# A change to a kernel

A Trainium2 kernel in Tile. Each change is traced through the code before it is run; then its result is given, and at the end why.

## The inputs

From the reference program:

~~~python
D_MODEL = 1024
BATCH = 1
SEQ = 256
DEPTH = 2
N_A = (DEPTH + 1) // 2
N_B = DEPTH // 2
HEAD_DIM = 64
A_GROUPS = 3
A_HEADS_PER_GROUP = 5
A_HEADS = A_GROUPS * A_HEADS_PER_GROUP
A_WIDTH = A_HEADS * HEAD_DIM
DILATED_PATTERNS = ((128, 1), (512, 4), (2048, 16))
QUERY_BLOCK = 128
ROT_DIM = HEAD_DIM // 4
ROPE_THETA = 500000.0
NEG_INF = -1e30
CHUNK = 128
GMLP_HALF = 2 * D_MODEL
GMLP_GROUPS = 8
N_EXPERT_GROUPS = 4
EXPERTS_PER_GROUP = 4
N_EXPERTS = N_EXPERT_GROUPS * EXPERTS_PER_GROUP
TOP_K_INNER = 2
D_EXPERT = 256
EPS = 1e-6
kernel_name = "hybrid_dilated_attn_gmlp_hmoe_encoder"
_drawn_inputs = setup_inputs
def setup_inputs(seed: int = 0) -> dict:
    key = jax.random.key(seed)
    ks = jax.random.split(key, 24)
    f32 = jnp.float32
    def nrm(k, shape, fan_in, s=1.0):
        return jax.random.normal(k, shape, f32) * (s * fan_in ** -0.5)
    def gain(k, shape):
        return 1.0 + 0.02 * jax.random.normal(k, shape, f32)
    D = D_MODEL
    return {
        "x": jax.random.normal(ks[0], (BATCH, SEQ, D), f32),
        "c": jax.random.normal(ks[1], (BATCH, D), f32),
        "norm_mix": gain(ks[2], (DEPTH, D)),
        "norm_ffn": gain(ks[3], (DEPTH, D)),
        "w_ada": nrm(ks[4], (DEPTH, D, 6 * D), D, 0.5),
        "b_ada": 0.01 * jax.random.normal(ks[5], (DEPTH, 6 * D), f32),
        "a_w_qkv": nrm(ks[6], (N_A, D, 3 * A_WIDTH), D),
        "a_w_o": nrm(ks[7], (N_A, A_WIDTH, D), A_WIDTH),
        "b_w_in": nrm(ks[8], (N_B, D, 2 * GMLP_HALF), D),
        "b_v_gain": gain(ks[9], (N_B, GMLP_HALF)),
        "b_w_s": nrm(ks[10], (N_B, GMLP_GROUPS, CHUNK, CHUNK), CHUNK),
        "b_b_s": 1.0 + 0.01 * jax.random.normal(ks[11], (N_B, GMLP_GROUPS, CHUNK), f32),
        "b_w_o": nrm(ks[12], (N_B, GMLP_HALF, D), GMLP_HALF),
        "r_w_group": nrm(ks[13], (DEPTH, D, N_EXPERT_GROUPS), D),
        "r_b_group": 0.01 * jax.random.normal(ks[14], (DEPTH, N_EXPERT_GROUPS), f32),
        "r_w_expert": nrm(ks[15], (DEPTH, N_EXPERT_GROUPS, D, EXPERTS_PER_GROUP), D),
        "r_b_expert": 0.01 * jax.random.normal(ks[16], (DEPTH, N_EXPERT_GROUPS, EXPERTS_PER_GROUP), f32),
        "e_w_gate": nrm(ks[17], (DEPTH, N_EXPERTS, D, D_EXPERT), D),
        "e_w_up": nrm(ks[18], (DEPTH, N_EXPERTS, D, D_EXPERT), D),
        "e_w_down": nrm(ks[19], (DEPTH, N_EXPERTS, D_EXPERT, D), D_EXPERT),
        "final_norm": gain(ks[20], (D,)),
    }
def setup_inputs(seed=0):
    import zlib
    import numpy as np
    out = dict(_drawn_inputs(seed))
    spreads = {}
    factors = {'norm_mix': 4.728,
     'norm_ffn': 3.771,
     'b_ada': 2.864,
     'b_v_gain': 8.0,
     'b_b_s': 8.0,
     'r_b_group': 5.013,
     'r_b_expert': 8.0,
     'final_norm': 2.951}
    for name, (base, spread) in spreads.items():
        noise = np.random.default_rng([zlib.crc32(name.encode()), seed]).standard_normal(out[name].shape)
        drawn = base * np.exp(spread * noise) if base else spread * noise
        out[name] = __import__('jax').numpy.asarray(drawn.astype(out[name].dtype))
    for name, factor in factors.items():
        out[name] = (out[name] * factor).astype(out[name].dtype)
    return out
~~~

## The kernel

This version passes the check below. Parts that the changes do not touch are left out, as marked.

~~~python
from contextlib import ExitStack
import concourse.bass as bass
import concourse.tile as tile
from concourse import mybir
from concourse._compat import with_exitstack
F32 = mybir.dt.float32
F32R = mybir.dt.float32r
BF16 = mybir.dt.bfloat16
I32 = mybir.dt.int32
U32 = mybir.dt.uint32
AF = mybir.ActivationFunctionType
OP = mybir.AluOpType
AX = mybir.AxisListType
PSUM = bass.MemoryType.PSUM
P = 128
D = 1024
T = 256
DC = D // P
NB = T // P
NH = 15
HD = 64
NE = 16
CAP = 32
SL = 2 * CAP
NEG = -1e30
EPS = 1e-6
W8, W4, K1 = 18, 8, 8
W2 = 8
F_Y = (4, 0, 0, 0)
RG = 0
I_LN = 1
W3 = 2
QA = 1
A_B = ((3, 0, 0, 0), (0, 0, 0, 0))
A_C = (1, 4, 6)
LB = 0
A_G = (1, 2, 1, 1, 1)
A_J = (1, 2, 3, 4, 5, 6, 7)
A_V, A_S, A_O = (3, 4, 6, 7), (0, 1, 1, 1, 1, 1, 1, 1, 1, 1, 1, 1, 1), (0, 0, 0, 1, 1, 1, 1, 1)
A_E = ((0, 0, 0, 0, 0, 0, 0, 0), (0, 0, 0, 0, 0, 0, 0, 0))
ON_PE = (tuple(range(12, 24)), tuple(range(0, 8)))
C_ID, C_IOTA, C_I16, C_G16, C_COS, C_SIN, C_FOLD, C_N = 0, 128, 160, 176, 192, 208, 224, 256
K_B, K_NORM, K_VG, K_C, K_S, K_N = 0, 96, 128, 144, 152, 160
@with_exitstack
def encoder(ctx: ExitStack, tc: tile.TileContext, a: dict, out: bass.AP, dbg=None):
    nc = tc.nc
    ctx.enter_context(tc.manual_schedule())
    const = ctx.enter_context(tc.tile_pool(name="const", bufs=1))
    w8 = ctx.enter_context(tc.tile_pool(name="w8", bufs=W8))
    w4 = ctx.enter_context(tc.tile_pool(name="w4", bufs=W4))
    k1 = ctx.enter_context(tc.tile_pool(name="k1", bufs=K1))
    sm = ctx.enter_context(tc.tile_pool(name="sm", bufs=3))
    ps = ctx.enter_context(tc.tile_pool(name="ps", bufs=1, space=PSUM))
    def big(name, shape=(P, 2048), dt=F32):
        return w8.tile(list(shape), dt, name=name, tag="w8")
    def mid(name, shape=(P, D), dt=F32):
        return w4.tile(list(shape), dt, name=name, tag="w4")
    def small(name, shape=(P, T), dt=F32):
        return k1.tile(list(shape), dt, name=name, tag="k1")
    def warm(n):
        p = bank("warm")
        for _ in range(n):
            mm(p, zeros.to_broadcast([P, P]), zeros.to_broadcast([P, 512]), start=True, stop=True)
    def load(name, src, shape=(P, 2048)):
        t = big(name, shape)
        nc.sync.dma_start(t, src)
        return t
    def bank(name, shape=(P, 512)):
        return ps.tile(list(shape), F32, name=name, tag="b", bufs=4)
    def bank2(name, shape=(P, 1024)):
        return ps.tile(list(shape), F32, name=name, tag="s", bufs=2)
    mm = nc.tensor.matmul
    V, S, G = nc.vector, nc.scalar, nc.gpsimd
    def rows(src, n):
        return bass.AP(tensor=src.tensor, offset=src.offset, ap=[[0, P], [1, n]])
    X = [const.tile([P, D], F32, name=f"X{b}") for b in range(NB)]
    cact = const.tile([P, D], F32, name="cact")
    cz = const.tile([P, DC, 37], F32, name="cz")
    G.memset(cz, 0.0)
    cst = const.tile([P, C_N], F32, name="cst")
    cols = const.tile([P, K_N], F32, name="cols")
    nc.sync.dma_start(cols, a["cols"])
    nc.sync.dma_start(cst, a["cst"][:, 0:C_N])
    trif = small("trif", (P, P))
    nc.sync.dma_start(trif, a["cst"][:, C_N:C_N + P])
    for b in range(NB):
        nc.sync.dma_start(X[b], a["x"][b * P:(b + 1) * P, :])
    rb = const.tile([P, 48], F32, name="rb")
    ident = cst[:, C_ID:C_ID + P]
    iota = cst[:, C_IOTA:C_IOTA + CAP]
    junk = const.tile([P, 512], BF16, name="junk")
    nhalf = const.tile([P, 1], F32, name="nhalf")
    G.memset(nhalf, -0.5)
    tri = const.tile([P, P], BF16, name="tri")
    G.tensor_copy(tri, trif)
    ones = const.tile([P, 1], BF16, name="ones")
    G.memset(ones, 1.0)
    zeros = const.tile([P, 1], BF16, name="zeros")
    G.memset(zeros, 0.0)
    sg = [const.tile([P, NB, 2, SL], F32, name=f"sg{i}") for i in range(2)]
    for t in sg:
        G.memset(t, 0.0)
    sx = const.tile([P, NB, 2, SL], F32R, name="sx")
    G.memset(sx.bitcast(F32), 0.0)
    modc = [const.tile([P, 48], F32, name=f"modc{l}") for l in range(2)]
    GS = {}
    FN, fin = [], []
    ada_next = [0]
    gt = {}
    def ada_cols(l, i):
        if i < 8:
            return (i, 8 + i)
        if i < 12:
            return (16 + 2 * (i - 8), 17 + 2 * (i - 8))
        if i < 20:
            return (24 + i - 12, 32 + i - 12)
        return (40 + 2 * (i - 20), 41 + 2 * (i - 20))
    def gains(l, f, j0, j1):
        if (l, f) not in GS:
            GS[l, f] = (const.tile([P, DC], F32, name=f"G{l}{f}"), const.tile([P, DC], F32, name=f"B{l}{f}"))
        g, b = GS[l, f]
        sh, sc = (24, 32) if f else (0, 8)
        kb = K_B + 48 * l
        kn = K_NORM + 16 * l + 8 * f
        for j in [slice(j0, j1)]:
            o = lambda base: slice(base + j0, base + j1)
            V.tensor_tensor(g[:, j], modc[l][:, o(sc)], cols[:, o(kb + sc)], op=OP.add)
            V.scalar_tensor_tensor(g[:, j], g[:, j], 1.0, cols[:, o(kn)], op0=OP.add, op1=OP.mult)
            V.tensor_tensor(b[:, j], modc[l][:, o(sh)], cols[:, o(kb + sh)], op=OP.add)
    def row_gate(l, f):
        ada_upto(24 * l + (24 if f else 12))
        c0 = 40 if f else 16
        col = sm.tile([P, DC], F32, name="gcol")
        V.tensor_tensor(col, modc[l][:, c0:c0 + 8], cols[:, K_B + 48 * l + c0:K_B + 48 * l + c0 + 8], op=OP.add)
        g = mid("gt")
        row_of(g, col)
        gt[l, f] = g
    def row_of(out, col):
        for h in range(2):
            p = bank("pgt", (P, 4, P))
            for j in range(4):
                nc.tensor.transpose(p[:, j, :], col[:, 4 * h + j:4 * h + j + 1].to_broadcast([P, P]), ident)
            S.activation(out[:, h * 512:(h + 1) * 512], p.rearrange("p a b -> p (a b)"), AF.Copy)
    ada_wait = []
    def ada_load(n):
        for _ in range(n):
            l, i = divmod(ada_next[0], 24)
            ada_next[0] += 1
            ada_wait.append((l, i, load("wada", a["w_ada"][l, i])))
    def ada(n, ahead=0):
        for _ in range(n):
            if not ada_wait:
                ada_load(1)
            l, i, w = ada_wait.pop(0)
            if i in ON_PE[l]:
                ada_mm(l, i, w)
            else:
                ada_tile(l, i, w)
                if i == 19:
                    gains(l, 1, 0, 8)
        if ahead > len(ada_wait):
            ada_load(ahead - len(ada_wait))
# ... lines 163 to 176 left out
    def ada_close():
        while rows_done:
            l, r0, n, t = rows_done.pop(0)
            p = bank("pcol", (P, 4, n))
            for q in range(4):
                mm(p[:, q, :], t[:, q * P:(q + 1) * P], cst[:, C_FOLD:C_FOLD + n], start=True, stop=True)
            V.tensor_copy(modc[l][:, 4 * r0:4 * (r0 + n)].rearrange("p (r q) -> p q r", q=4), p)
            gains(l, 0 if r0 == 0 else 1, 0, 8)
    def ada_tile(l, i, w):
        for h, c in enumerate(ada_cols(l, i)):
            V.scalar_tensor_tensor(w[:, h * D:(h + 1) * D], w[:, h * D:(h + 1) * D], 1.0, cact, op0=OP.mult, op1=OP.mult,
                                   accum_out=modc[l][:, c:c + 1])
    def ada_upto(n):
        while ada_next[0] - len(ada_wait) < n:
            ada(1)
        ada_close()
    def square(src, n, ss):
        S.activation(junk, src[:, n * 512:(n + 1) * 512], AF.Square, scale=1.0 / 32.0,
                     accum_out=ss[:, n:n + 1])
    def rstd(ss):
        V.scalar_tensor_tensor(ss[:, 2:3], ss[:, 0:1], EPS, ss[:, 1:2], op0=OP.add, op1=OP.add)
        r = sm.tile([P, 1], F32, name="rstd")
        G.tensor_tensor(r, ss[:, 2:3], nhalf, op=OP.pow)
        return r
    def sums():
        return [sm.tile([P, 3], F32, name="ss") for b in range(NB)]
    def turn_x(xT, b, h, eng):
        p = bank("ptr", (P, 4, P))
        for j in range(4):
            nc.tensor.transpose(p[:, j, :], X[b][:, (4 * h + j) * P:(4 * h + j + 1) * P], ident)
        o = xT[:, 4 * h:4 * h + 4, b * P:(b + 1) * P]
        if eng is S:
            S.activation(o, p, AF.Copy)
        else:
            eng.tensor_copy(o, p)
    def turn_all(squares=True):
        xT = big("xT", (P, DC, T))
        for h in range(2):
            for b in range(NB):
                turn_x(xT, b, h, V if h == squares else S)
                if squares and h == 0:
                    square(X[b], 1, fin[b])
        return xT, [rstd(fin[b]) for b in range(NB)]
    def row_scale(rs):
        p = bank("prs", (P, T))
        for b in range(NB):
            nc.tensor.transpose(p[:, b * P:(b + 1) * P], rs[b].to_broadcast([P, P]), ident)
        r = small("rsr")
        V.tensor_copy(r, p)
        return r
    def natural(x):
        return x.rearrange("p (m r) -> p r m", r=2)
    def parity(x):
        return x.rearrange("p (r m) -> p r m", r=2)
    def modulate(l, j, xT, rsr, hx, w, n, done=None):
        g, bb = GS[l, 0]
        t = small("hj")
# ... lines 234 to 248 left out
    def split(w, n, m=P):
        hi, lo = mid("whi", dt=F32R), mid("wlo", dt=F32R)
        S.activation(hi[:m, :n], w, AF.Copy)
        V.tensor_tensor(lo[:m, :n], w, hi[:m, :n].bitcast(F32), op=OP.subtract)
        return hi, lo
    def residual(y, g, b, n):
        sl = slice(n * 512, (n + 1) * 512)
        t = mid("rt", (P, 512))
        V.tensor_tensor(t, y[:, sl], g[:, sl], op=OP.mult)
        V.tensor_tensor(X[b][:, sl], X[b][:, sl], t, op=OP.add)
        if (b, n) == (0, 0):
            fin[:] = sums()
        if n == 0:
            square(X[b], n, fin[b])
    RT = {}
    def router_load(l):
        RT[l] = small("wr", (P, DC, 32))
        nc.sync.dma_start(RT[l], a["w_r"][l])
    def router_prep(l):
        ada_upto(24 * l + 20)
        g, bb = GS[l, 1]
        wr = RT[l]
        wg = const.tile([P, DC, 32], F32, name="wg", tag="wg", bufs=1)
        V.tensor_tensor(wg, wr, g[:, :, None].to_broadcast([P, DC, 32]), op=OP.mult)
        p = bank("plb", (P, 24))
        for k in range(DC):
            mm(p, bb[:, k:k + 1].to_broadcast([P, P]), wr[:, k, 0:24], start=(k == 0), stop=(k == 7))
        lb = sm.tile([P, 24], F32, name="lb", bufs=1)
        V.tensor_tensor(lb, p, rb[:, 24 * l:24 * l + 24], op=OP.add)
        RT[l] = (wg, lb)
    def three(x, w):
        return ((x[0], w[0]), (x[1], w[0]), (x[0], w[1]))
    WTS = {}
    def weights(l, p, part):
        w = WTS.setdefault((l, p), {})
        if part not in w and p < 8:
            w[part] = True
            if part < 2:
                for e in range(2):
                    w[e, part] = load("wgu", a["e_gu"][l, 2 * p + e, part])
            else:
                for e in range(2):
                    w[2, e] = load("wdn", a["e_dn"][l, 2 * p + e], (P, 2, D))
    def attention():
        csil = sm.tile([P, DC], F32, name="csil", bufs=1)
# ... lines 294 to 312 left out
        def acc(b, n):
            return pq[b, n][:, :480] if n < 2 else pk[b][:, (n - 2) * 512:(n - 2) * 512 + 480]
        def project(o, j, w):
            for b in range(NB):
                for i, (x_, w_) in enumerate(three(hx, w)):
                    for n in range(2):
                        mm(o(b, n), x_[:, j, b * P:(b + 1) * P], w_[:, n * 480:(n + 1) * 480],
                           start=(j == 0 and i == 0), stop=(j == 7 and i == 2))
# ... lines 321 to 334 left out
        QK = [big("QK", (P, 30, HD)) for b in range(NB)]
# ... lines 336 to 344 left out
        VV = big("VV", (P, NB, 960))
        QT = [big("QT", (P, 8, T)) for _ in range(2)]
        def rope(b):
            r1, r2 = QK[b][:, :, 0:8], QK[b][:, :, 8:16]
            cos = cst[:, None, C_COS + 8 * b:C_COS + 8 * b + 8].to_broadcast([P, 30, 8])
            sin = cst[:, None, C_SIN + 8 * b:C_SIN + 8 * b + 8].to_broadcast([P, 30, 8])
            t = mid("rope", (P, 4, 30, 8))
            V.tensor_tensor(t[:, 0], r1, cos, op=OP.mult)
            V.tensor_tensor(t[:, 1], r2, sin, op=OP.mult)
            V.tensor_tensor(t[:, 2], r2, cos, op=OP.mult)
            V.tensor_tensor(t[:, 3], r1, sin, op=OP.mult)
            V.tensor_tensor(r1, t[:, 0], t[:, 1], op=OP.subtract)
            V.tensor_tensor(r2, t[:, 2], t[:, 3], op=OP.add)
        def turn_qk(b, u):
            p = bank2("pT", (P, 8, P))
            for c in range(8):
                w = P if c < 7 else HD
                src = QK[b].rearrange("p h d -> p (h d)")[:, u * 960 + c * P:u * 960 + c * P + w]
                nc.tensor.transpose(p[:w, c, :], src, ident)
            sl = slice(b * P, (b + 1) * P)
            S.activation(QT[u][:, 0:7, sl], p[:, 0:7, :], AF.Copy)
            V.tensor_copy(QT[u][:HD, 7, sl], p[:HD, 7, :])
        pav, PT, prob, tot = {}, {}, {}, {}
        mask = []
        def score(s):
            h, qb = divmod(s, 2)
            p = bank2("pS")
            own = slice(qb * P, (qb + 1) * P)
            for g, (c0, keys) in enumerate(((128, slice(0, T)), (512, own), (384, own))):
                i = 3 * h + g
                r = slice((i % 2) * HD, (i % 2) * HD + HD)
                mm(p[:, c0:c0 + keys.stop - keys.start], QT[0][r, i // 2, own], QT[1][r, i // 2, keys],
                   start=True, stop=True)
            return p
        def soften(s, p):
            e = mid("prob", (P, 512))
            mn = sm.tile([P, 1], F32, name="mn")
            V.tensor_tensor_reduce(e, p[:, 128:640], mask[0][:, s % 2, :], -0.125, -NEG, OP.add, OP.min, mn)
            tot[s] = sm.tile([P, 1], F32, name="tot")
            S.activation(e, e, AF.Exp, bias=mn, scale=-1.0, accum_out=tot[s])
            prob[s] = e
        def normalise(s):
            ri = sm.tile([P, 1], F32, name="ri")
            V.reciprocal(ri, tot.pop(s))
            V.tensor_scalar_mul(prob[s], prob[s], ri)
        def turn(s):
            h, qb = divmod(s, 2)
            if qb == 0:
                PT[h] = PT[h - 1] if h % 2 else big("PT", (P, 2, 4, T))
            e = prob.pop(s)
            p = bank("pP", (P, 4, P))
            for c in range(4):
                nc.tensor.transpose(p[:, c, :], e[:, c * P:(c + 1) * P], ident)
            S.activation(PT[h][:, h % 2, :, qb * P:(qb + 1) * P], p, AF.Copy)
# ... lines 399 to 448 left out
        def load_wo(i):
            if i < 3:
                wo[i] = load("wo", a["w_o"][2 * i * P:(2 * i + 2) * P, :].rearrange("(k p) d -> p k d", p=P), (P, 2, D))
            else:
                wo[i] = big("wo", (P, 2, D))
                nc.sync.dma_start(wo[i][:, 0, :], a["w_o"][6 * P:7 * P, :])
                nc.sync.dma_start(wo[i][:HD, 1, :], a["w_o"][7 * P:7 * P + HD, :])
        def split_wo(c):
            m = P if c < 7 else HD
            return split(wo[c // 2][:m, c % 2, :], D, m)
        y, ws = [], {}
        def project_out(c):
            m = P if c < 7 else HD
            for d in (c, c + 1, c + 2):
                if d < 8 and d not in ws:
                    if d % 2 == 0 and d // 2 not in wo:
                        load_wo(d // 2)
                    ws[d] = split_wo(d)
            if c < 6:
                for b in range(NB):
                    proj_out(y, b, ox, ws[c], c, m, c == 0, False)
# ... lines 470 to 507 left out
        for n in range(2):
            for b in range(NB):
                for c in (6, 7):
                    proj_out(y, b, ox, ws[c], c, P if c < 7 else HD, False, c == 7, (n,))
                residual(y[b], gt[0, 0], b, n)
    def proj_out(y, b, x, w, c, m, first, last, ns=(0, 1)):
        for i, (x_, w_) in enumerate(three(x, w)):
            for n in ns:
                mm(y[b][:, n * 512:(n + 1) * 512], x_[:m, c, b * P:(b + 1) * P], w_[:m, n * 512:(n + 1) * 512],
                   start=(first and i == 0), stop=(last and i == 2))
    IN, INS = {}, {}
    def in_load(j):
        if j not in IN:
            IN[j] = load("win", a["w_in"][j])
    def in_split(j, u):
        if (j, u) not in INS:
            INS[j, u] = split(IN[j][:, u * D:(u + 1) * D], D)
        return INS[j, u]
    def gating():
# ... lines 527 to 532 left out
        def acc(b, n):
            return pq[b, n] if n < 2 else pk[b][:, (n - 2) * 512:(n - 1) * 512]
        win, ws = {}, {}
        def fetch_load(t):
            if t < 8 and t not in win:
                win[t] = load("win", a["w_in"][8 + t])
        def fetch(i):
            if i < 16:
                t = i // 2
                fetch_load(t)
                ws[i] = split(win[t][:, (i % 2) * D:(i % 2 + 1) * D], D)
        wo, wos = {}, {}
        def fetch_o(c):
            if c < 16:
                if c % 2 == 0:
                    wo[c // 2] = load("bwo", a["b_wo"][c // 2], (P, 2, D))
                wos[c] = split(wo[c // 2][:, c % 2, :], D)
# ... lines 550 to 568 left out
        st = [sm.tile([P, 4, 6], F32, name="bst") for b in range(NB)]
# ... lines 570 to 575 left out
        def layer_norm():
            mv = [sm.tile([P, 2], F32, name="bmv") for b in range(NB)]
            r = [sm.tile([P, 2], F32, name="lrs") for b in range(NB)]
            for b in range(NB):
                V.bn_aggr(mv[b], st[b].rearrange("p a b -> p (a b)"))
                V.tensor_scalar_add(r[b][:, 0:1], mv[b][:, 1:2], EPS)
                G.tensor_tensor(r[b][:, 1:2], r[b][:, 0:1], nhalf, op=OP.pow)
            for b in range(NB):
                V.tensor_scalar(vv[b], vv[b], mv[b][:, 0:1], r[b][:, 1:2], op0=OP.subtract, op1=OP.mult)
# ... lines 585 to 590 left out
        held = []
        def gate_split():
            while held:
                c, tf = held.pop(0)
                hi = gx[0][c // 8][:, c % 8, :]
                S.activation(hi, tf, AF.Copy)
                V.tensor_tensor(gx[1][c // 8][:, c % 8, :], tf, hi.bitcast(F32), op=OP.subtract)
        def gate_chunk(c):
            gate_split()
            p = bank("pvs", (P, T))
            for b in range(NB):
                mm(p[:, b * P:(b + 1) * P], vv[b][:, c * P:(c + 1) * P], wsb[:, c // 2, :], start=True, stop=True)
            t = small("gch", (P, NB, P))
            V.scalar_tensor_tensor(t, p.rearrange("p (b q) -> p b q", b=NB), cols[:, K_VG + c:K_VG + c + 1],
                                   bsb[:, c // 2:c // 2 + 1, :].to_broadcast([P, NB, P]), op0=OP.mult, op1=OP.add)
            tf = t.rearrange("p b q -> p (b q)")
            V.tensor_tensor(tf, tf, uT[c // 4][:, c % 4, :], op=OP.mult)
            held.append((c, tf))
# ... lines 609 to 633 left out
        for c in range(16):
# ... lines 635 to 643 left out
            if c in A_C:
                ada(min(1, 48 + len(ada_wait) - ada_next[0]))
            if c == 9:
                row_gate(1, 0)
# ... lines 648 to 658 left out
    def experts(l):
# ... lines 660 to 678 left out
        L = sm.tile([P, NB, 24], F32, name="L", bufs=1)
# ... lines 680 to 684 left out
        def fill(k):
            for _ in range(k):
                b, n = fills.pop(0)
                sl = slice(n * 512, (n + 1) * 512)
                mm(y[b][:, sl], ident, X[b][:, sl], start=True, stop=False, skip_group_check=True)
        def gate_at(i):
            if l == 1 and RG == i:
                row_gate(l, 1)
# ... lines 693 to 696 left out
        m8 = sm.tile([P, 2, NB, 8], F32, name="m8", bufs=1)
        i8 = sm.tile([P, 2, NB, 8], U32, name="i8", bufs=1)
# ... lines 699 to 704 left out
        ls = sm.tile([P, NB, NE], F32, name="ls", bufs=1)
# ... lines 706 to 711 left out
        oh = sm.tile([P, 2, NB, NE], F32, name="oh", bufs=1)
        for k in range(2):
            V.tensor_tensor(oh[:, k], i16, i8[:, 1, :, k:k + 1].to_broadcast([P, NB, NE]), op=OP.is_equal)
        a16 = sm.tile([P, NB, NE], BF16, name="a16", bufs=1)
        V.tensor_tensor(a16, oh[:, 0], oh[:, 1], op=OP.add)
        pr = bank("pr", (P, NB, NE))
        for b in range(NB):
            mm(pr[:, b, :], tri, a16[:, b, :], start=True, stop=True)
        pc = bank("pc", (P, NB, NE))
        mm(pc, ones.to_broadcast([P, P]), a16, start=True, stop=True)
        fill(F_Y[1])
        gate_at(1)
        warm(W3)
        rk = sm.tile([P, NB, NE], F32, name="rk", bufs=1)
        V.tensor_tensor(rk, pr, a16, op=OP.mult)
        sel = mid("sel", (P, NB, NE, CAP), F32R)
        for h in range(2):
            for b in range(NB):
                es = slice(8 * h, 8 * h + 8)
                V.tensor_tensor(sel[:, b, es, :], iota[:, None, :].to_broadcast([P, 8, CAP]),
                                rk[:, b, es, None].to_broadcast([P, 8, CAP]), op=OP.is_equal)
        mb = sm.tile([P, NB, 8], F32, name="mb", bufs=1)
        V.tensor_reduce(mb, pc.rearrange("p b (q e) -> p b q e", e=2), axis=AX.X, op=OP.max)
        z = sm.tile([P, NB, 5], F32, name="z", bufs=1)
        V.tensor_tensor(z[:, :, 0:4], L[:, :, 0:4], m8[:, 0, :, 0:1].to_broadcast([P, NB, 4]), op=OP.subtract)
        V.tensor_tensor(z[:, :, 4:5], m8[:, 1, :, 1:2], m8[:, 1, :, 0:1], op=OP.subtract)
        S.activation(z, z, AF.Exp)
        dn = sm.tile([P, 2, NB], F32, name="dn", bufs=1)
        V.tensor_reduce(dn[:, 0, :], z[:, :, 0:4], axis=AX.X, op=OP.add)
        V.tensor_scalar_add(dn[:, 1, :], z[:, :, 4], 1.0)
        V.reciprocal(dn, dn)
        V.tensor_tensor(dn[:, 0, :], dn[:, 0, :], dn[:, 1, :], op=OP.mult)
        V.tensor_tensor(dn[:, 1, :], dn[:, 0, :], z[:, :, 4], op=OP.mult)
        for k in range(2):
            V.tensor_tensor(oh[:, k], oh[:, k], dn[:, k, :, None].to_broadcast([P, NB, NE]), op=OP.mult)
        gf = sm.tile([P, NB, NE], F32, name="gate", bufs=1)
        V.tensor_tensor(gf, oh[:, 0], oh[:, 1], op=OP.add)
        def weigh(p):
            t = sg[p % 2]
            es = slice(2 * p, 2 * p + 2)
            for b in range(NB):
                G.tensor_tensor(t[:, b, :, b * CAP:(b + 1) * CAP], sel[:, b, es, :].bitcast(F32),
                                gf[:, b, es, None].to_broadcast([P, 2, CAP]), op=OP.mult)
            return t
        mc = sm.tile([P, 2, 8], F32, name="mc", bufs=1)
        V.tensor_tensor(mc[:, 0, :], mb[:, 0, :], mb[:, 1, :], op=OP.max)
        nx = sm.tile([P, 8], I32, name="nx", bufs=1)
        V.tensor_scalar(mc[:, 1, :], mc[:, 0, :], CAP + 0.5, None, op0=OP.is_gt)
        V.scalar_tensor_tensor(mc[:, 1, :], mc[:, 0, :], 2 * CAP + 0.5, mc[:, 1, :], op0=OP.is_gt, op1=OP.add)
        V.scalar_tensor_tensor(nx, mc[:, 0, :], 3 * CAP + 0.5, mc[:, 1, :], op0=OP.is_gt, op1=OP.add)
        xeT, pgu = {}, {}
        def gather(o, d0, d1):
            pg = {}
            for xi, x_ in enumerate((xhi, xlo)):
                for d in range(d0, d1):
                    if d % 4 == 0 and xi == 0:
                        xeT[o, d // 4] = big("xeT", (P, 4, 8, SL))
                    if xi == 0:
                        pg[d] = bank("pg", (P, 8, SL))
                    for b in range(NB):
                        mm(pg[d][:, :, b * CAP:(b + 1) * CAP], x_[:, b, d * P:(d + 1) * P],
                           sel[:, b, 8 * o:8 * o + 8, :], start=(b == 0 and xi == 0), stop=(xi == 1),
                           skip_group_check=True)
            for d in range(d0, d1):
                t = xeT[o, d // 4][:, d % 4]
                if d % (2 if o or l else 4):
                    S.activation(t, pg[d], AF.Identity, bias=bb[:, d:d + 1], scale=g[:, d:d + 1])
                else:
                    V.tensor_scalar(t, pg[d], g[:, d:d + 1], bb[:, d:d + 1], op0=OP.mult, op1=OP.add)
        def gate_up(p, o, x):
            n = 512 // len(o)
            for i, t in enumerate(o):
                for k in range(DC):
                    for e in range(2):
                        c = (k % 4) * 512 + i * n
                        mm(t[e * SL:(e + 1) * SL, 0:n], x(k, e), WTS[l, p][e, k // 4][:, c:c + n],
                           start=(k == 0), stop=(k == 7), skip_group_check=True)
        def slots(src, t=None):
            t = bank("pst", (P, T)) if t is None else t[:, 0:T]
            for b in range(NB):
                nc.tensor.transpose(t[:, b * P:(b + 1) * P], src[:, b].rearrange("p e c -> p (e c)"), ident)
            gs_ = sm.tile([P, 1], F32, name="gs", bufs=4)
            S.activation(junk[:, :T], t, AF.Copy, accum_out=gs_)
            st = small("ST", dt=F32R)
            V.tensor_scalar(st, t, 0.0, None, op0=OP.is_gt)
            return gs_, st
        def activate(gate, up, gs_):
            s = small("silu")
            S.activation(s, gate, AF.Silu)
            V.scalar_tensor_tensor(s, up, gs_, s, op0=OP.mult, op1=OP.mult)
            return s
        def turn(s, t=None):
            t = bank("pat", (P, 2, P)) if t is None else t[:, 0:T].rearrange("p (f q) -> p f q", f=2)
            for f in range(2):
                nc.tensor.transpose(t[:, f, :], s[:, f * P:(f + 1) * P], ident)
            o = small("atT", (P, 2, P))
            V.tensor_copy(o, t)
            return o
        def down(p, at, ts=(None, None), Y=None, last=False):
            hi, lo, w = Y or (mid("yhi", dt=F32R), mid("ylo", dt=F32R), mid("yw"))
            for n in range(2):
                t = bank("pd") if ts[n] is None else ts[n]
                for f in range(2):
                    for e in range(2):
                        mm(t[e * SL:(e + 1) * SL, :], at[:, f, e * SL:(e + 1) * SL],
                           WTS[l, p][2, e][:, f, n * 512:(n + 1) * 512], start=(f == 0), stop=(f == 1),
                           skip_group_check=True)
                sl = slice(n * 512, (n + 1) * 512)
                V.tensor_tensor(w[:, sl], t, gt[l, 1][:, sl], op=OP.mult)
                if not last or n == 0:
                    S.activation(hi[:, sl], w[:, sl], AF.Copy)
                if not last:
                    V.tensor_tensor(lo[:, sl], w[:, sl], hi[:, sl].bitcast(F32), op=OP.subtract)
            if last:
                sl = slice(0, 512)
                V.tensor_tensor(lo[:, sl], w[:, sl], hi[:, sl].bitcast(F32), op=OP.subtract)
            return hi, lo, w
        def scatter(st, Y, first, last, bs=(0, 1), ns=(0, 1)):
            for b in bs:
                for xi in range(2):
                    for n in ns:
                        mm(y[b][:, n * 512:(n + 1) * 512], st[:, b * P:(b + 1) * P],
                           Y[xi][:, n * 512:(n + 1) * 512], start=(first and xi == 0),
                           stop=(last and xi == 1), skip_group_check=True)
        def extra(p):
            v = nc.values_load(nx[0:1, p:p + 1], min_val=0, max_val=3)
            with tc.If(v > 0):
                rx = sm.tile([P, NB, 2], F32, name="rx", bufs=1)
                V.tensor_copy(rx, rk[:, :, 2 * p:2 * p + 2])
                with tc.For_i(0, v, 1):
                    V.tensor_scalar_add(rx, rx, -float(CAP))
                    gx = small("gx", (P, NB, 2, SL))
                    for b in range(NB):
                        V.tensor_tensor(sx[:, b, :, b * CAP:(b + 1) * CAP], iota[:, None, :].to_broadcast([P, 2, CAP]),
                                        rx[:, b, :, None].to_broadcast([P, 2, CAP]), op=OP.is_equal)
                    for b in range(NB):
                        V.tensor_tensor(gx[:, b], sx[:, b].bitcast(F32),
                                        gf[:, b, 2 * p:2 * p + 2, None].to_broadcast([P, 2, SL]), op=OP.mult)
                    sxf = sx.rearrange("p b e c -> p b (e c)")
                    xr = mid("xr")
                    tx = [bank("px") for _ in range(3)]
                    for n in range(2):
                        t = tx[n]
                        for b in range(NB):
                            for xi, x_ in enumerate((xhi, xlo)):
                                mm(t, sxf[:, b, :], x_[:, b, n * 512:(n + 1) * 512], start=(b == 0 and xi == 0),
                                   stop=(b == 1 and xi == 1))
                        if n:
                            V.tensor_copy(xr[:, n * 512:(n + 1) * 512], t)
                        else:
                            S.activation(xr[:, n * 512:(n + 1) * 512], t, AF.Copy)
                    Y = mid("yhi", dt=F32R), mid("ylo", dt=F32R), mid("yw")
                    xe = Y[2].rearrange("p (d s) -> p d s", d=DC)
                    for h in range(2):
                        t = tx[2 - 2 * h].rearrange("p (a b) -> p a b", a=4)
                        for j in range(4):
                            nc.tensor.transpose(t[:, j, :], xr[:, (4 * h + j) * P:(4 * h + j + 1) * P], ident)
                        for j in range(4):
                            d = 4 * h + j
                            if h:
                                V.tensor_scalar(xe[:, d, :], t[:, j, :], g[:, d:d + 1], bb[:, d:d + 1],
                                                op0=OP.mult, op1=OP.add)
                            else:
                                S.activation(xe[:, d, :], t[:, j, :], AF.Identity, bias=bb[:, d:d + 1],
                                             scale=g[:, d:d + 1])
                    gs_, st = slots(gx, tx[1])
                    gate_up(p, (tx[2], tx[0]), lambda k, e: xe[:, k, e * SL:(e + 1) * SL])
                    Y = down(p, turn(activate(tx[2][:, 0:T], tx[0][:, 0:T], gs_), tx[1]), (tx[0], tx[2]), Y)
                    for n in range(2):
                        scatter(st, Y, False, False, ns=(n,))
        weights(l, 0, 0)
        weights(l, 0, 1)
        weights(l, 0, 2)
        weights(l, 1, 0)
        weights(l, 1, 1)
        gather(0, 0, 4)
        fill(F_Y[2])
        gate_at(2)
        ada(A_B[l][1])
        gather(0, 4, 6)
        fill(F_Y[3])
        gate_at(3)
        ada(A_B[l][2])
        gather(0, 6, 8)
        fill(len(fills))
        nxt = slots(weigh(0))
        sgn = weigh(1)
        ada(A_B[l][3])
        prev = None
        for p in range(8):
            gs_, st = nxt
            pgu[p] = bank("pgu")
            gate_up(p, [pgu[p]], lambda k, e: xeT[p // 4, k // 4][:, k % 4, 2 * (p % 4) + e, :])
            weights(l, p + 1, 2)
            if p > 3:
                weights(l, p + 2, 0)
            if l == 1 and p == 7:
                FN.append(load("fn", rows(a["fn"], D), (P, D)))
            if p == 0 and l == 0:
                ada_close()
                row_gate(l, 1)
            extra(p)
            weights(l, p + 2, 0)
            weights(l, p + 2, 1)
            act = activate(pgu[p][:, 0:T], pgu[p][:, T:2 * T], gs_)
            if p + 1 < 8:
                nxt = slots(sgn)
                if p + 2 < 8:
                    sgn = weigh(p + 2)
            if p < 4:
                gather(1, 2 * p, 2 * p + 2)
            ada(A_E[l][p])
            if prev:
                scatter(*prev, False, False, (0,))
            at = turn(act)
            if prev:
                scatter(*prev, False, False, (1,))
            prev = (st, down(p, at, last=p == 7))
        if l == 0:
            in_load(0)
            ada_load(1)
            in_split(0, 0)
        st, Y = prev
        for b in range(NB):
            s = st[:, b * P:(b + 1) * P]
            mm(y[b][:, 0:512], s, Y[0][:, 0:512], start=False, stop=False, skip_group_check=True)
            mm(y[b][:, 512:D], s.bitcast(F32), Y[2][:, 512:D], start=False, stop=True,
               skip_group_check=True)
            mm(y[b][:, 0:512], s, Y[1][:, 0:512], start=False, stop=True, skip_group_check=True)
        (store if l else refresh)(y)
    def refresh(y):
        fin[:] = sums()
        for b in range(NB):
            for n in range(2):
                sl = slice(n * 512, (n + 1) * 512)
                V.tensor_copy(X[b][:, sl], y[b][:, sl])
                square(X[b], n, fin[b])
    def store(y):
        ss = sums()
        z = big("z", (P, NB, D))
        junk2 = mid("junk", dt=BF16)
        for b in range(NB):
            S.activation(junk2, y[b], AF.Square, scale=1.0 / 32.0, accum_out=ss[b][:, 0:1])
        r = [sm.tile([P, 1], F32, name="rstd") for b in range(NB)]
        for b in range(NB):
            V.tensor_scalar_add(ss[b][:, 1:2], ss[b][:, 0:1], EPS)
            G.tensor_tensor(r[b], ss[b][:, 1:2], nhalf, op=OP.pow)
            V.tensor_tensor(z[:, b, :], y[b], FN[0], op=OP.mult)
        for b in range(NB):
            for n in range(2):
                sl = slice(n * 512, (n + 1) * 512)
                o = mid("o", (P, 512))
                if b:
                    V.tensor_scalar_mul(o, z[:, b, sl], r[b])
                else:
                    S.activation(o, z[:, b, sl], AF.Copy, scale=r[b])
                (nc.scalar if n else nc.sync).dma_start(out[b * P:(b + 1) * P, sl], o)
    attention()
    if dbg: dbg("X_attn", X)
# ... lines 971 to 975 left out
def _layout(np, i):
    f = lambda n: np.asarray(i[n])
    ada = f("w_ada").transpose(0, 2, 1).reshape(2, 6, DC, P, D)
    tiles = []
# ... lines 980 to 1030 left out
def kernel(**inputs):
    import numpy as np
    import concourse.bacc as bacc
    from concourse.bass_utils import run_bass_kernel_spmd
    arrays = _layout(np, inputs)
    nc = bacc.Bacc("TRN2", target_bir_lowering=False, num_devices=1)
    a = {n: nc.dram_tensor(n, v.shape, F32, kind="ExternalInput").ap() for n, v in arrays.items()}
    out = nc.dram_tensor("out", (T, D), F32, kind="ExternalOutput").ap()
    with tile.TileContext(nc) as tc:
        encoder(tc, a, out)
    r = run_bass_kernel_spmd(nc, [arrays], core_ids=[0])
    return r.results[0]["out"].reshape(1, T, D)
~~~

## The check

Each version is built for the chip and then run in the instruction-level simulator with its race detector on. The run must end, and the outputs must be finite and agree with the reference within bounds. A version can fail by a data race, a semaphore race, a deadlock, NaN or inf, wrong values, a read of memory that it has not written, or a refusal by the build. The simulator fills memory that was never written with NaN and refuses most reads of bytes that still belong to an earlier tile. Tile gives a tile its slot at its first write; tiles of one tag take their slots in the order in which the code first writes them, while other ready work may be reordered; a deadlock over slots is found when the kernel is built. The race detector takes semaphore waits and drains, with what follows from them, as order. Queue order serves between TensorE's matmuls and transposes, except in the row-tile case below; on another engine it does not order a compute instruction's write after an earlier compute instruction's read, whatever the distance. It also counts as data races, when nothing orders them, two engines on one PSUM bank and 32-partition quadrant, reads included; two matmuls from different row tiles of one tiling mode into one bank and quadrant; and two Pool instructions in which different Q7 cores both read or both write the same 16 partitions, the cores being counted from each operand's start partition. A wait on an engine's compute instruction covers its earlier compute instructions. Most reads of SBUF or PSUM bytes last written under another tensor's name are refused, padding included.

## Change 1, to the kernel above

~~~diff
--- before.py
+++ after.py
@@ -97,9 +97,7 @@
     G.memset(ones, 1.0)
     zeros = const.tile([P, 1], BF16, name="zeros")
     G.memset(zeros, 0.0)
-    sg = [const.tile([P, NB, 2, SL], F32, name=f"sg{i}") for i in range(2)]
-    for t in sg:
-        G.memset(t, 0.0)
+    sg = [const.tile([P, NB, 4, CAP], F32, name=f"sg{i}") for i in range(2)]
     sx = const.tile([P, NB, 2, SL], F32R, name="sx")
     G.memset(sx.bitcast(F32), 0.0)
     modc = [const.tile([P, 48], F32, name=f"modc{l}") for l in range(2)]
@@ -746,12 +744,11 @@
             V.tensor_tensor(oh[:, k], oh[:, k], dn[:, k, :, None].to_broadcast([P, NB, NE]), op=OP.mult)
         gf = sm.tile([P, NB, NE], F32, name="gate", bufs=1)
         V.tensor_tensor(gf, oh[:, 0], oh[:, 1], op=OP.add)
-        def weigh(p):
-            t = sg[p % 2]
-            es = slice(2 * p, 2 * p + 2)
-            for b in range(NB):
-                G.tensor_tensor(t[:, b, :, b * CAP:(b + 1) * CAP], sel[:, b, es, :].bitcast(F32),
-                                gf[:, b, es, None].to_broadcast([P, 2, CAP]), op=OP.mult)
+        def weigh(r):
+            t = sg[r % 2]
+            for b, i, e, n in ((0, 0, 4 * r, 4), (1, 2, 4 * r, 2), (1, 0, 4 * r + 2, 2)):
+                G.tensor_tensor(t[:, b, i:i + n, :], sel[:, b, e:e + n, :].bitcast(F32),
+                                gf[:, b, e:e + n, None].to_broadcast([P, n, CAP]), op=OP.mult)
             return t
         mc = sm.tile([P, 2, 8], F32, name="mc", bufs=1)
         V.tensor_tensor(mc[:, 0, :], mb[:, 0, :], mb[:, 1, :], op=OP.max)
@@ -795,6 +792,51 @@
             st = small("ST", dt=F32R)
             V.tensor_scalar(st, t, 0.0, None, op0=OP.is_gt)
             return gs_, st
+        def group(src):
+            t = bank("pst", (P, T))
+            for b in range(NB):
+                nc.tensor.transpose(t[:, b * P:(b + 1) * P], src[:, b].rearrange("p e c -> p (e c)"), ident)
+            gs = []
+            for o in range(2):
+                gs.append(sm.tile([P, 1], F32, name="gs", bufs=4))
+                for h in range(2):
+                    rs_, b = slice(h * SL, (h + 1) * SL), h ^ o
+                    S.activation(junk[rs_, :P], t[rs_, b * P:(b + 1) * P], AF.Copy, accum_out=gs[o][rs_, :])
+            st = small("ST", dt=F32R)
+            V.tensor_scalar(st, t, 0.0, None, op0=OP.is_gt)
+            return gs, st
+        def gate_up_pair(p, t):
+            for k in range(DC):
+                for q in range(4):
+                    e, b = q % 2, (q // 2) ^ (p % 2)
+                    c = (k % 4) * 512
+                    mm(t[q * CAP:(q + 1) * CAP, :],
+                       xeT[p // 4, k // 4][:, k % 4, 2 * (p % 4) + e, b * CAP:(b + 1) * CAP],
+                       WTS[l, p][e, k // 4][:, c:c + 512], start=(k == 0), stop=(k == 7), skip_group_check=True)
+        def down_pair(p, at, Y):
+            w = mid("yw") if p < 6 else Y[2]
+            for n in range(2):
+                t = bank("pd")
+                for f in range(2):
+                    for q in range(4):
+                        mm(t[q * CAP:(q + 1) * CAP, :], at[:, f, q * CAP:(q + 1) * CAP],
+                           WTS[l, p][2, q % 2][:, f, n * 512:(n + 1) * 512], start=(f == 0), stop=(f == 1),
+                           skip_group_check=True)
+                sl = slice(n * 512, (n + 1) * 512)
+                if p < 6 or n == 0:
+                    V.tensor_tensor(w[:, 0:512] if p > 5 else w[:, sl], t, gt[l, 1][:, sl], op=OP.mult)
+                for h in range(2):
+                    rs_, b = slice(h * SL, (h + 1) * SL), h ^ (p % 2)
+                    if p > 5 and n:
+                        V.tensor_tensor(Y[3][rs_, b, :], t[rs_, :], gt[l, 1][rs_, sl], op=OP.mult)
+                        continue
+                    S.activation(Y[0][b][rs_, sl], w[rs_, sl], AF.Copy)
+                    V.tensor_tensor(Y[1][b][rs_, sl], w[rs_, sl], Y[0][b][rs_, sl].bitcast(F32), op=OP.subtract)
+        def outputs(p):
+            if p < 6:
+                return [[mid(n, dt=F32R) for b in range(NB)] for n in ("yhi", "ylo")]
+            hi, lo, w = mid("yhi", (P, NB, 512), F32R), mid("ylo", (P, NB, 512), F32R), mid("yw", (P, NB, 512))
+            return [[hi[:, b, :] for b in range(NB)], [lo[:, b, :] for b in range(NB)], mid("yw0", (P, 512)), w]
         def activate(gate, up, gs_):
             s = small("silu")
             S.activation(s, gate, AF.Silu)
@@ -807,32 +849,12 @@
             o = small("atT", (P, 2, P))
             V.tensor_copy(o, t)
             return o
-        def down(p, at, ts=(None, None), Y=None, last=False):
-            hi, lo, w = Y or (mid("yhi", dt=F32R), mid("ylo", dt=F32R), mid("yw"))
-            for n in range(2):
-                t = bank("pd") if ts[n] is None else ts[n]
-                for f in range(2):
-                    for e in range(2):
-                        mm(t[e * SL:(e + 1) * SL, :], at[:, f, e * SL:(e + 1) * SL],
-                           WTS[l, p][2, e][:, f, n * 512:(n + 1) * 512], start=(f == 0), stop=(f == 1),
-                           skip_group_check=True)
-                sl = slice(n * 512, (n + 1) * 512)
-                V.tensor_tensor(w[:, sl], t, gt[l, 1][:, sl], op=OP.mult)
-                if not last or n == 0:
-                    S.activation(hi[:, sl], w[:, sl], AF.Copy)
-                if not last:
-                    V.tensor_tensor(lo[:, sl], w[:, sl], hi[:, sl].bitcast(F32), op=OP.subtract)
-            if last:
-                sl = slice(0, 512)
-                V.tensor_tensor(lo[:, sl], w[:, sl], hi[:, sl].bitcast(F32), op=OP.subtract)
-            return hi, lo, w
-        def scatter(st, Y, first, last, bs=(0, 1), ns=(0, 1)):
+        def scatter(st, Y, bs=(0, 1), ns=(0, 1)):
             for b in bs:
                 for xi in range(2):
                     for n in ns:
                         mm(y[b][:, n * 512:(n + 1) * 512], st[:, b * P:(b + 1) * P],
-                           Y[xi][:, n * 512:(n + 1) * 512], start=(first and xi == 0),
-                           stop=(last and xi == 1), skip_group_check=True)
+                           Y[xi][b][:, n * 512:(n + 1) * 512], start=False, stop=False, skip_group_check=True)
         def extra(p):
             v = nc.values_load(nx[0:1, p:p + 1], min_val=0, max_val=3)
             with tc.If(v > 0):
@@ -848,7 +870,7 @@
                         V.tensor_tensor(gx[:, b], sx[:, b].bitcast(F32),
                                         gf[:, b, 2 * p:2 * p + 2, None].to_broadcast([P, 2, SL]), op=OP.mult)
                     sxf = sx.rearrange("p b e c -> p b (e c)")
-                    xr = mid("xr")
+                    xr = X[0]
                     tx = [bank("px") for _ in range(3)]
                     for n in range(2):
                         t = tx[n]
@@ -860,8 +882,8 @@
                             V.tensor_copy(xr[:, n * 512:(n + 1) * 512], t)
                         else:
                             S.activation(xr[:, n * 512:(n + 1) * 512], t, AF.Copy)
-                    Y = mid("yhi", dt=F32R), mid("ylo", dt=F32R), mid("yw")
-                    xe = Y[2].rearrange("p (d s) -> p d s", d=DC)
+                    w = X[1]
+                    xe = w.rearrange("p (d s) -> p d s", d=DC)
                     for h in range(2):
                         t = tx[2 - 2 * h].rearrange("p (a b) -> p a b", a=4)
                         for j in range(4):
@@ -876,9 +898,24 @@
                                              scale=g[:, d:d + 1])
                     gs_, st = slots(gx, tx[1])
                     gate_up(p, (tx[2], tx[0]), lambda k, e: xe[:, k, e * SL:(e + 1) * SL])
-                    Y = down(p, turn(activate(tx[2][:, 0:T], tx[0][:, 0:T], gs_), tx[1]), (tx[0], tx[2]), Y)
+                    at = turn(activate(tx[2][:, 0:T], tx[0][:, 0:T], gs_), tx[1])
                     for n in range(2):
-                        scatter(st, Y, False, False, ns=(n,))
+                        t = tx[2 * n]
+                        for f in range(2):
+                            for e in range(2):
+                                mm(t[e * SL:(e + 1) * SL, :], at[:, f, e * SL:(e + 1) * SL],
+                                   WTS[l, p][2, e][:, f, n * 512:(n + 1) * 512], start=(f == 0), stop=(f == 1),
+                                   skip_group_check=True)
+                    yx = mid("yx", (P, 2, 512), F32R)
+                    for n in range(2):
+                        sl = slice(n * 512, (n + 1) * 512)
+                        V.tensor_tensor(w[:, sl], tx[2 * n], gt[l, 1][:, sl], op=OP.mult)
+                        S.activation(yx[:, 0, :], w[:, sl], AF.Copy)
+                        V.tensor_tensor(yx[:, 1, :], w[:, sl], yx[:, 0, :].bitcast(F32), op=OP.subtract)
+                        for b in range(NB):
+                            for i in range(2):
+                                mm(y[b][:, sl], st[:, b * P:(b + 1) * P], yx[:, i, :], start=False, stop=False,
+                                   skip_group_check=True)
         weights(l, 0, 0)
         weights(l, 0, 1)
         weights(l, 0, 2)
@@ -894,14 +931,13 @@
         ada(A_B[l][2])
         gather(0, 6, 8)
         fill(len(fills))
-        nxt = slots(weigh(0))
-        sgn = weigh(1)
+        grp = {0: group(weigh(0))}
         ada(A_B[l][3])
-        prev = None
+        Y = {}
         for p in range(8):
-            gs_, st = nxt
+            r = p // 2
             pgu[p] = bank("pgu")
-            gate_up(p, [pgu[p]], lambda k, e: xeT[p // 4, k // 4][:, k % 4, 2 * (p % 4) + e, :])
+            gate_up_pair(p, pgu[p])
             weights(l, p + 1, 2)
             if p > 3:
                 weights(l, p + 2, 0)
@@ -913,31 +949,32 @@
             extra(p)
             weights(l, p + 2, 0)
             weights(l, p + 2, 1)
-            act = activate(pgu[p][:, 0:T], pgu[p][:, T:2 * T], gs_)
-            if p + 1 < 8:
-                nxt = slots(sgn)
-                if p + 2 < 8:
-                    sgn = weigh(p + 2)
+            act = activate(pgu[p][:, 0:T], pgu[p][:, T:2 * T], grp[r][0][p % 2])
+            if r < 3:
+                if p % 2:
+                    grp[r + 1] = group(sgn)
+                else:
+                    sgn = weigh(r + 1)
             if p < 4:
                 gather(1, 2 * p, 2 * p + 2)
-            ada(A_E[l][p])
-            if prev:
-                scatter(*prev, False, False, (0,))
+            if p == 2 or p > 3:
+                scatter(grp[r - 1][1], Y[r - 1], (p % 2,))
             at = turn(act)
-            if prev:
-                scatter(*prev, False, False, (1,))
-            prev = (st, down(p, at, last=p == 7))
+            if p == 2:
+                scatter(grp[r - 1][1], Y[r - 1], (1,))
+            if p % 2 == 0:
+                Y[r] = outputs(p)
+            down_pair(p, at, Y[r])
         if l == 0:
             in_load(0)
             ada_load(1)
             in_split(0, 0)
-        st, Y = prev
+        st, Y = grp[3][1], Y[3]
         for b in range(NB):
             s = st[:, b * P:(b + 1) * P]
-            mm(y[b][:, 0:512], s, Y[0][:, 0:512], start=False, stop=False, skip_group_check=True)
-            mm(y[b][:, 512:D], s.bitcast(F32), Y[2][:, 512:D], start=False, stop=True,
-               skip_group_check=True)
-            mm(y[b][:, 0:512], s, Y[1][:, 0:512], start=False, stop=True, skip_group_check=True)
+            mm(y[b][:, 0:512], s, Y[0][b], start=False, stop=False, skip_group_check=True)
+            mm(y[b][:, 512:D], s.bitcast(F32), Y[3][:, b, :], start=False, stop=True, skip_group_check=True)
+            mm(y[b][:, 0:512], s, Y[1][b], start=False, stop=True, skip_group_check=True)
         (store if l else refresh)(y)
     def refresh(y):
         fin[:] = sums()
~~~

### Trace

1. Hunks in order.
- a. `sg` becomes `[P, NB, 4, CAP]` with the same bytes; its two Pool memsets go.
- b. `weigh(r)` makes three Pool writes into `sg[r % 2]`.
- c. New `group`, `gate_up_pair`, `down_pair`, `outputs`; tags `b`, `gs`, `k1`, `w4`; 32-partition matmul outputs.
- d. `down` goes; `scatter` indexes `Y[xi][b]`, with no start flag.
- e. `extra` uses `X[0]` and `X[1]` as scratch, with its own down matmuls and one `yx` tile in `w4`.
- f. The main loop works in groups `r = p // 2`; `ada(A_E[l][p])` goes; the final matmuls change.
Partly left out: the allocation of `y`, `xhi`, `xlo`, `fills`, and what else is live in `w4` and `w8`.

2. Does `sg` need the memset? For b=0 the write covers `i=0:4`. For b=1, `(1, 2, 4r, 2)` covers 2:4 and `(1, 0, 4r+2, 2)` covers 0:2. Every byte is written before `group` reads it. The three writes start at partition 0 and span 128, so each Q7 core keeps its own 16 partitions. The removed memsets ordered only `sg`.

3. Row layout of the group. After the transpose, row q*32+c of the b=0 half is expert 4r+q. In the b=1 half, q=0,1 are experts 4r+2, 4r+3 and q=2,3 are 4r, 4r+1.
`gate_up_pair` sets `e = q % 2`, `b = (q // 2) ^ (p % 2)`. Even p=2r: rows 0:64 are experts 4r, 4r+1 of block 0, rows 64:128 the same experts of block 1. Odd p: rows 0:64 are experts 4r+2, 4r+3 of block 1, rows 64:128 those of block 0.
`gs[0]`: h=0 reads b=0 rows 0:64 (4r, 4r+1), h=1 reads b=1 rows 64:128 (4r, 4r+1). `gs[1]`: h=0 reads b=1 rows 0:64 (4r+2, 4r+3), h=1 reads b=0 rows 64:128 (4r+2, 4r+3). Both match. Each accumulator slice starts at the partition of its input, and both halves of each `gs` are written.

4. `down_pair` placement, `b = h ^ (p % 2)`. Even p writes `Y[.][0]` rows 0:64 and `Y[.][1]` rows 64:128; odd p writes the other two halves. `Y[.][0]` then holds 4r..4r+3 in order, and `Y[.][1]` holds 4r+2, 4r+3, 4r, 4r+1. That equals the row order of `st` for each block. `WTS[l, p][2, q % 2]` matches e. All SBUF inputs of the subtract share `rs_`, so they start in one quadrant.

5. PSUM flags. The four q outputs start at partitions 0, 32, 64, 96, each with K=128, so they are column tiles of one row tile. The Trainium skill, PSUM — Partial Sum Buffer, states that `first_mm` clears bits only on the quadrants written, and that groups in different quadrants of one bank are independent. The interleaved `start=(k == 0)` groups do not clear each other. `y` is started by `fill` with `start=True`; `fill(len(fills))` precedes the loop.

6. Scatter coverage. p=2: `(p % 2,)` gives block 0 of group 0, then `(1,)` gives block 1. p=3: none. p=4, 5: blocks 0, 1 of group 1. p=6, 7: blocks 0, 1 of group 2. The tail covers group 3. `Y[r-1]` is complete after `down_pair(2r-1)`, before the first read. No block is added twice.

7. Group 3 shapes. For p=6, `Y[0][b]` is `[P, 512]`; n=0 gives `sl=0:512`, in range, and `w = Y[2]` is `(P, 512)`. For n=1 the `continue` skips those lines and writes `Y[3][rs_, b, :]`. p=6 and p=7 fill all four half-tiles of `Y[3]`. The tail reads only written rows.

8. Is `X` free as scratch? The printed `fill` reads are all issued before the loop, and Tile orders the scratch writes after them. `refresh` rewrites both `X[b]` fully, and `store` reads only `y`. `gather` and `extra` read `xhi`, `xlo`. In `extra`, `xe` in `X[1]` is read by `gate_up` before `w[:, sl]` overwrites it. The down matmuls go to `tx[0]` and `tx[2]` after `activate` has read them. `yx` is rewritten at n=1 after its n=0 matmul reads, a tracked dependency on one tile.

9. Tag `w4`, 8 slots of 4 KiB. Held across the loop: `sel` until `weigh(3)` at p=4, and `gt[l, 1]`. `xhi` is indexed `[:, b, d*P..]`, 8 KiB per partition, so it does not fit a 4 KiB slot.
- p=0: sel, gt, Y0 (4), yw: 7. p=1 `extra`: sel, gt, Y0, yx: 7.
- p=2 `extra`: 7. Both Y0 scatters come before `outputs(2)`, so `down_pair` again needs 7.
- p=4 `extra`: sel, gt, Y1, yx: 7. Then sel is released after `weigh(3)`, and the block-0 scatter frees two tiles. `down_pair(4)` first writes yw, hi[0], lo[0], hi[1], lo[1]. With gt and Y1's two block-1 tiles, held until p=5: 1+2+5 = 8.
- p=5 `extra`: gt, 2, Y2 (4), yx: 8, with the p=4 yw released. Then the block-1 scatter frees two; yw makes 6.
- p=6: gt, Y2 block 1 (2), yw0, hi, lo, yw: 7. p=7 `extra` adds yx: 8.
- Layer 0 tail: gt is done, Y3 holds hi, lo, yw; `in_split` takes two: 5.
The peak equals the pool. The old loop peaked at 8 too at `extra` (sel, gt, previous hi and lo, xr and three Y), which bounds the unseen `w4` holders to none in that window.

10. Tags `k1` and `gs`. `gs` has 4 slots: at odd p, `activate` has used both `gs` of group r before `group` takes two more. At `extra`, at most two are held plus one. In `k1`, `st` of r-1 lives until p=2r+1, beside `st` of r; `extra` adds gx, ST, silu, atT: 6. At p=5, three `st` plus silu: 4. Both are under 8.

11. Tag `b`, 4 banks. In `extra`, `pgu` plus three `px` make 4, as printed before. After `activate` frees `pgu`, `pst`, two `pg`, `pat` and two `pd` each have readers that do not wait on later allocations. ScalarE and VectorE both read `pst`; the tracker serialises two engines on one bank within a tile.

12. Removed `ada(A_E[l][p])`: all entries are 0, and `ahead=0 > len(ada_wait)` is false, so the call did nothing. The `weights` calls are unchanged, and each weight is last read at the same p.

13. Weighing. The index mapping, coverage and flags close. The riskiest point is the full `w4` pool at p=4, 5 and 7. It closes through the extra `if p == 2: scatter(..., (1,))` and the release of `sel` after `weigh(3)`. The riskiest new access is the scratch write to `X[0]`, closed by `fill(len(fills))` before the loop and by `refresh`. The version is expected to pass, with a slot deadlock as the remaining risk.

Verdict before the run: it passes the check (chance of passing: 70 in 100).

### Result

The version passed the check. It also gave the right result on a Trainium2 chip.

## Why change 1 passed

A near version deadlocked:

~~~text
DeadlockException: Deadlock detected!
Tile yx_2904 (needed by I-2801, BassTileConditionalBlock from kernel.py::860) is waiting for a slot of tag 'w4' of pool 'w4' (bufs=8); only 7 of that tag's slots are held (by gt_1590, yhi_2250, yhi_2713, yhi_2714, ylo_2252, ylo_2715, ylo_2716), but this control-flow block can't start until as many are free as its body uses.
If the tiles on a line above must be live at the same time, raise bufs= for their tag or give some of them another tag.
  line 1076, in kernel: with tile.TileContext(nc) as tc:
~~~

From that version to this one:

~~~diff
--- before.py
+++ after.py
@@ -907,7 +907,7 @@
                                    WTS[l, p][2, e][:, f, n * 512:(n + 1) * 512], start=(f == 0), stop=(f == 1),
                                    skip_group_check=True)
+                    yx = mid("yx", (P, 2, 512), F32R)
                     for n in range(2):
                         sl = slice(n * 512, (n + 1) * 512)
-                        yx = mid("yx", (P, 2, 512), F32R)
                         V.tensor_tensor(w[:, sl], tx[2 * n], gt[l, 1][:, sl], op=OP.mult)
                         S.activation(yx[:, 0, :], w[:, sl], AF.Copy)
~~~

The tightest place is tag `w4` (`bufs=8`) at `extra(p)`. The deciding rule comes from the near version's message: a control-flow block "can't start until as many are free as its body uses".

The message lists seven holders: `gt_1590`, three `yhi` and three `ylo`. That likely is p=5. There `gt[l, 1]`, the block-1 pair of `Y[1]` and the four tiles of `Y[2]` make 1+2+4 = 7. `sel` is gone after `weigh(3)`. The block-1 pair is freed only by `scatter(grp[r - 1][1], Y[r - 1], (p % 2,))`, which follows `extra(p)`, so one slot is free.

In the near version `yx = mid("yx", (P, 2, 512), F32R)` stood inside `for n in range(2):`. The `tc.If` body then used two `w4` tiles, and 7+2 = 9 exceeds 8, so `yx_2904` waited. Here the line stands above the loop, one tile serves both n, and 7+1 = 8 fits. `xr = X[0]` and `w = X[1]` keep the other scratch out of `w4`. By count, p=7 also holds seven (`gt`, two of `Y[2]`, four of `Y[3]`); no message lists the holders of that trip.

The old body used four `w4` tiles, against four holders: `sel`, `gt`, the previous `yhi` and `ylo`.

The trace in hindsight. Step 9 decided it: its p=5 count "gt, 2, Y2 (4), yx: 8" matches the message's seven holders plus one `yx`. Step 13 named the full pool but did not name the single `yx` allocation among its closing lines. Its claim that the `if p == 2` scatter closes p=4, 5 and 7 is false: that scatter frees block 1 of group 0, which matters at p=2, where without it `sel`, `gt`, that pair, the four tiles of `Y[1]` and `yw` would make nine.

Step 10, "`st` of r-1 lives until p=2r+1", is false for r=1: both scatters of group 0 run at p=2, not 3. Step 8, "`store` reads only `y`", is false: it also reads `FN[0]` and `nhalf`, though not `X`.

Steps 5 and 8 rested on the left-out `fills`, step 9 on the left-out `xhi` allocation, step 10 on unseen `k1` holders. The pass settles the slot-deadlock doubt.

To carry over. When a change allocates tiles of a shared tag inside a `tc.If` body, count every allocation in the body, including each trip of a Python loop, and add the tiles held across the block at its fullest trip. If that sum does not exceed `bufs`, that tag does not keep the block from starting, as with 7+1 = 8 here; the near version's 7+2 = 9 did.
